# A change to a kernel

A Trainium2 kernel in Tile. Each change is traced through the code before it is run; then its result is given, and at the end why.

## The inputs

From the reference program:

~~~python
D_MODEL = 1024
BATCH = 1
SEQ = 128
DEPTH = 1
DEC_BATCH = 1
DEC_SEQ = 512
PAST_LEN = 256
GRID_W = 64
ML_HEADS = 4
ML_HEAD_DIM = D_MODEL // ML_HEADS
ML_WIDTH = ML_HEADS * ML_HEAD_DIM
DA_HEADS = 8
DA_HEAD_DIM = D_MODEL // (2 * DA_HEADS)
DA_V_DIM = 2 * DA_HEAD_DIM
DA_QK_WIDTH = 2 * DA_HEADS * DA_HEAD_DIM
DA_WIDTH = DA_HEADS * DA_V_DIM
D_FF = 2816
N_MOD = 9
N_GATE_COLS = 4 * ML_HEADS
CHUNK = 128
Q_BLOCK = 128
ROPE_BASE = 10000.0
EPS = 1e-6
IN_SIZES = (ML_WIDTH, ML_WIDTH, ML_WIDTH, ML_WIDTH, N_GATE_COLS,
            DA_QK_WIDTH, DA_QK_WIDTH, DA_WIDTH, D_MODEL, D_MODEL)
D_IN = 4 * ML_WIDTH + N_GATE_COLS + 2 * DA_QK_WIDTH + DA_WIDTH + 2 * D_MODEL
kernel_name = 'diffusion_hybrid_mlstm_diffattn_step'
~~~

The reference program's inputs, by name, type and shape:

~~~text
x_prompt: float32 [1, 128, 1024]
x_sample: float32 [1, 512, 1024]
c: float32 [1, 1024]
cache_k: float32 [1, 1, 256, 8, 2, 64]
cache_v: float32 [1, 1, 256, 8, 128]
state_C: float32 [1, 1, 2, 4, 256, 256]
state_n: float32 [1, 1, 2, 4, 256]
state_m: float32 [1, 1, 2, 4]
c_ctx: float32 [1024]
w_ada: float32 [1, 1024, 9216]
b_ada: float32 [1, 9216]
g_norm: float32 [1, 3, 1024]
ffn1_w1: float32 [1, 1024, 2816]
ffn1_w3: float32 [1, 1024, 2816]
ffn1_w2: float32 [1, 2816, 1024]
ffn2_w1: float32 [1, 1024, 2816]
ffn2_w3: float32 [1, 1024, 2816]
ffn2_w2: float32 [1, 2816, 1024]
w_in: float32 [1, 1024, 9232]
b_gate: float32 [1, 16]
g_qn: float32 [1, 64]
g_kn: float32 [1, 64]
lam_q1: float32 [1, 64]
lam_k1: float32 [1, 64]
lam_q2: float32 [1, 64]
lam_k2: float32 [1, 64]
g_sub: float32 [1, 128]
g_mh: float32 [1, 4, 256]
w_br_m: float32 [1, 1024, 1024]
w_br_d: float32 [1, 1024, 1024]
w_out: float32 [1, 1024, 1024]
~~~

## The kernel

This version passes the check below. Parts that the changes do not touch are left out, as marked.

~~~python
from contextlib import ExitStack
import concourse.bass as bass
import concourse.tile as tile
from concourse import mybir
from concourse._compat import with_exitstack
F32 = mybir.dt.float32
F32R = mybir.dt.float32r
BF16 = mybir.dt.bfloat16
AF = mybir.ActivationFunctionType
ALU = mybir.AluOpType
AX = mybir.AxisListType
PSUM = bass.MemoryType.PSUM
DRAM = bass.MemoryType.DRAM
D = 1024
F = 2816
NS = 512
NP = 128
T = NS + NP
HALF = T // 2
KT = D // 128
FB = F // 256
# ... lines 22 to 26 left out
def tile_trunk(ctx: ExitStack, tc: tile.TileContext, a: dict):
    nc = tc.nc
    act = nc.scalar.activation
    vec = nc.vector
    pool_e = nc.gpsimd
    def tt(eng, out, in0, in1, op):
        return eng.tensor_tensor(out=out, in0=in0, in1=in1, op=op)
    def stt(out, in0, scalar, in1, op0, op1):
        return vec.scalar_tensor_tensor(out=out, in0=in0, scalar=scalar, in1=in1, op0=op0, op1=op1)
# ... lines 36 to 40 left out
    def mm(*args, **kw):
# ... lines 42 to 48 left out
    cp = ctx.enter_context(tc.tile_pool(name="const", bufs=1))
# ... lines 50 to 52 left out
    dp = ctx.enter_context(tc.tile_pool(name="scratch", bufs=1, space=DRAM))
    in_order = [True]
    def dma(out, in_):
        ins = nc.sync.dma_start(out=out, in_=in_)
        if in_order[0]:
            tc.keep_in_program_order(ins)
        return ins
    def load(pool, shape, src, **kw):
        t = pool.tile(shape, F32, **kw)
        dma(t, src)
        return t
    right = ExitStack()
    ntmp = right.enter_context(tc.tile_pool(name="ntmp", bufs=1, side="right"))
    def residual():
        stack = ExitStack()
        pool = stack.enter_context(tc.tile_pool(name="x1", bufs=1, side="right", reuse_waits="tile"))
# ... lines 69 to 71 left out
    for hf in range(2):
# ... lines 73 to 81 left out
    scale = cp.tile([128, 3, KT, 2], F32, name="scale")
# ... lines 83 to 88 left out
    def half(hf):
        return slice(hf * HALF, (hf + 1) * HALF)
    def load_raw(src):
        return load(rawp, [128, 2048], src, tag="raw", name="raw")
# ... lines 93 to 97 left out
    def split_w(src, pool=None, tag="w"):
# ... lines 99 to 103 left out
        mm(ps, lh, rh, start=first, stop=False)
        mm(ps, lh, rl, start=False, stop=False)
        mm(ps, ll, rh, start=False, stop=last)
    class Banks:
        def __init__(self, pool):
            self.pool, self.order = pool, list(range(8))
        def tile(self, shape, dtype, tag, name):
            i = self.order.pop(0)
            self.order.append(i)
            return self.pool.tile(shape, dtype, tag=f"b{i}", name=name)
# ... lines 114 to 117 left out
    def rstd_of(pool, ss, inv_n, shape, tag, bufs=1, ytag=None, ybufs=1):
# ... lines 119 to 123 left out
        act(y, t, AF.Exp, scale=-0.5)
        newton_rsqrt(y, v, t)
        return y
    class Stats:
        def __init__(self, x, hf, tmp, places=None):
# ... lines 129 to 131 left out
        def add(self, d):
# ... lines 133 to 148 left out
            ps = psum.tile([128, 512], F32, tag="mm", name="ps_ss")
# ... lines 150 to 152 left out
    def norm_apply(x, n, m_shift, hf, d, rs, hH, hL, place, by_act):
        cs = half(hf)
# ... lines 155 to 158 left out
        for s0, s1, j in SEGS[hf]:
            c = slice(s0 - cs.start, s1 - cs.start)
            sh, sc = shift[:, d, j : j + 1], scale[:, n, d, j : j + 1]
# ... lines 162 to 164 left out
            else:
                stt(t[:, c], x[d][:, s0:s1], sc, rs[:, c], ALU.mult, ALU.mult)
                act(h, t[:, c], AF.Identity, bias=sh)
                ins = stt(hL[:, d, s0:s1], t[:, c], sh, h.bitcast(F32), ALU.add, ALU.subtract)
        if by_act:
            act(hH[:, d, cs], t, AF.Copy)
            ins = tt(vec, hL[:, d, cs], t, hH[:, d, cs].bitcast(F32), ALU.subtract)
# ... lines 172 to 177 left out
    def add_residual(x, ps, d, hf, gate):
        c0 = hf * HALF
        for s0, s1, j in SEGS[hf]:
            ins = stt(x[d][:, s0:s1], ps[:, s0 - c0 : s1 - c0], gate[:, d, j : j + 1], x[d][:, s0:s1], ALU.mult, ALU.add)
# ... lines 182 to 184 left out
    GROUPS = ((3, 7), (7, FB))
# ... lines 186 to 188 left out
        return psum.tile([128, 512], F32, tag="mm", name="ps_f")[:, :HALF]
    class Granule:
        def __init__(self, nk, fetch):
            self.nk, self.fetch = nk, fetch
        def load(self):
            self.raw = rawp.tile([128, 2048], F32, tag="raw", name="raw")[:, : 512 * self.nk].rearrange("p (k n) -> p k n", n=256)
            return self.fetch(self.raw)
        def two(self, pool, tag, n, bufs):
            return [pool.tile([128, n], F32R, tag=tag + c, name="w" + tag, bufs=bufs)[:, : n // 4 * self.nk] for c in "HL"]
        def parts(self, fp):
            nk, raw = self.nk, self.raw
            lo, hi = raw[:, :, 0:128], raw[:, :, 128:256]
            B, C = self.two(fp, "B", 1024, 2), self.two(fp, "C", 512, 3)
# ... lines 202 to 220 left out
    class Whole(Granule):
        def split(self, fp=None):
# ... lines 223 to 226 left out
            else:
                B, C = ([fp.tile([128, m], F32R, tag=tag + c, name="w" + tag, bufs=b) for c in "HL"] for tag, m, b in (("B", 1024, 2), ("C", 512, 3)))
# ... lines 229 to 238 left out
    class HalfStep:
# ... lines 240 to 257 left out
        def silu_tile(self, f, hf):
            return self.tmp.tile([128, HALF], F32, tag=("nsq", "nt")[f], name="s", bufs=2)
# ... lines 260 to 263 left out
        def operand_sums(self, pair):
# ... lines 265 to 291 left out
            ):
                f(i, r)
                if (f, i) == (low, S2):
                    behind = prev.ins
# ... lines 296 to 321 left out
        def copy_of(self, p, tag, bufs=1):
# ... lines 323 to 325 left out
        def products(self, work, between, then=(), behind=None, prepared=False):
# ... lines 327 to 332 left out
            for i, (gr, A, done, used) in enumerate(work):
                last = i + 1 == n
# ... lines 335 to 383 left out
        def add(self, p, u):
# ... lines 385 to 387 left out
        def up_done(self, b):
            box = {}
# ... lines 390 to 405 left out
        def fetch_w2(self, b0, b1, j):
            def f(raw):
                n = b1 - b0
                for h in range(2):
                    ins = dma(raw[:, h * n : (h + 1) * n], self.w2[b0:b1, :, h, 256 * j : 256 * j + 256].rearrange("b p n -> p b n"))
# ... lines 411 to 417 left out
        def run_whole(self, x, gate, final, between):
            work = self.up_work()
            down = [Whole(b1 - b0, self.fetch_w2(b0, b1, j)) for b0, b1 in PLAIN_GROUPS for j in range(4)]
            G = range(len(PLAIN_GROUPS))
            at = [[self.ops[i] for i in (A11, S1, S2, A12)], [self.ops[i] for i in (S4, A22, S3)], [self.ops[i] for i in (S1, S2)]]
            def fetch(q, i):
                b0, b1 = PLAIN_GROUPS[q]
                nc.gpsimd.dma_start(out=at[q][i][:, :, : b1 - b0].bitcast(F32), in_=self.g_dram[i, :, :, b0:b1, :])
# ... lines 426 to 428 left out
            for q, tag, nb in ((1, "gA", 4), (2, "SO", 4), (2, "gB", 3)):
                at[q].append(self.fp.tile([128, 2, nb, HALF], F32R, tag=tag, name="op"))
# ... lines 431 to 444 left out
            for q in G:
                last = q == G[-1]
# ... lines 447 to 462 left out
        def run(self, x, gate, final, behind=None):
# ... lines 464 to 469 left out
            def fetch(q, i, eng=nc.sync):
                b0, b1 = ((0, n), *GROUPS)[q]
                eng.dma_start(out=at[q][i][:, :, : b1 - b0].bitcast(F32), in_=self.g_dram[i, :, :, b0:b1, :])
# ... lines 473 to 489 left out
            last = [
# ... lines 491 to 495 left out
            for j in range(4):
                ahead = down[j + 2] if j < 2 else last[j - 2][0]
                loaded = ahead.load()
                with tc.issue_after(loaded):
                    for i in ((A11, S1), (S2, A12), (S3,), ())[j]:
                        fetch(1, i)
                if j < 3:
                    down[j + 1].split()
                else:
                    last[0][0].parts(self.fp)
                    last[0][0].sums()
                for hf in range(2):
                    for f in range(2):
# ... lines 509 to 514 left out
                        add_residual(x, p, 2 * j + f, hf, gate)
                    if j == 3:
                        for i in ((A22, S4), (A11, S1))[hf]:
                            fetch(1 + hf, i, nc.gpsimd)
            self.products(last, nothing, prepared=True)
    csil_dram = dp.tile([2, D], F32, name="csil_dram")
    class Two(list):
        def __getitem__(self, idx):
            return list.__getitem__(self, idx[1])
    class Columns:
        def __init__(self, n):
            self.todo, self.then, self.next, self.left = list(range(n)), {}, [], [8] * (n // 8)
        def place(self, n, csil, load, ahead=2):
# ... lines 528 to 534 stand in the diff
            self.n -= 1
            n, (raw, junk) = self.todo.pop(0), self.next.pop(0)
            ct = 16 + n
            with ExitStack() as st:
                if behind is not None:
                    st.enter_context(tc.issue_after(behind.ins))
                for v in range(2):
                    vec.tensor_tensor_reduce(
                        out=junk, in0=raw, in1=self.csil[:, v, :], op0=ALU.mult, op1=ALU.add, scale=1.0, scalar=0.0,
                        accum_out=mod[:, ct, v : v + 1],
                    )
            self.fetch()
            m = n // 8
            self.left[m] -= 1
            if self.left[m] == 0:
                j = slice(16 + 8 * m, 24 + 8 * m)
                tt(vec, mod[:, j, :], mod[:, j, :], b_ada[:, j, None].to_broadcast([128, 8, 2]), ALU.add)
                if m in self.then:
                    self.then[m]()
    x_dram = dp.tile([128, KT, T], F32, name="x_dram")
    hh2 = []
    stats = []
    with ExitStack() as ph:
        fp = ph.enter_context(tc.tile_pool(name="ffn1", bufs=1))
        psum = Banks(ph.enter_context(tc.tile_pool(name="ps1", bufs=1, space=PSUM)))
        small = fp.tile([128, 768], F32, tag="gA", name="small")
# ... lines 561 to 566 left out
        hs = HalfStep(1, fp, ntmp, psum, a["w1a"], a["w3a"], a["w2a"], FB)
        class Modulate:
            def __init__(self):
# ... lines 570 to 572 left out
                st = [Stats(x, hf, ntmp) for hf in range(2)]
# ... lines 574 to 578 left out
            def weights(self, w1, w3):
                W = [[wp.tile([128, 2048], F32R, tag="w" + t, name="wH") for t in "HL"] for _ in range(2)]
                raws = [rawp.tile([128, 2048], F32, tag="raw", name="raw") for _ in range(2)]
                for k in range(2):
                    cs = slice(1024 * k, 1024 * k + 1024)
# ... lines 584 to 590 left out
            def load(self, k):
                self.raw[k] = load(fp, [128, 2048], a["w_ada_k"][k], tag=("s1", "s2", "s4", "SO")[k % 4], name="raw_a")
            def product(self, k):
                raw = self.raw.pop(k)
                ps = psum.tile([128, 512], F32, tag="mm", name="ps_a")
# ... lines 596 to 608 left out
            def columns(self, k):
                row = self.row.pop(k)
                ps = psum.tile([128, 512], F32, tag="mm", name="ps_at")
# ... lines 612 to 644 left out
        psum.order = [6, 7]
# ... lines 646 to 648 left out
        psum.order = list(range(6))
        ps = {u: [acc_tile(psum) for _ in range(2)] for u in units}
        psum.order = [6, 7]
# ... lines 652 to 662 left out
        psum.order = [6, 7, 0, 1, 2, 3, 4, 5]
# ... lines 664 to 673 left out
        ada_p = ada.enter_context(tc.tile_pool(name="ada", bufs=1, side="right", reuse_waits="tile"))
        csil = ada_p.tile([128, 2, D], F32, name="csil")
# ... lines 676 to 678 left out
        junk = ada_p.tile([128, D], BF16, name="junk")
        columns = Columns(56)
        columns.then = {
            0: lambda: ts(half_m[:, 0], m_of(2), 0.5, ALU.mult), 2: lambda: scale_of(1, 4), 5: lambda: scale_of(2, 7),
            6: lambda: ts(half_m[:, 1], m_of(8), 0.5, ALU.mult),
        }
        def load_columns(src):
            raw = ada_p.tile([128, D], F32, tag="raw", name="raw_a", bufs=2)
            nc.gpsimd.dma_start(out=raw, in_=src)
            return raw, junk
        columns.place(8, csil, load_columns)
        box = {}
        def modulation(i, at):
            if i < 20:
                if 2 <= i < 18 and at and i % 2 == 0:
                    columns.tile(hs.at_vec)
# ... lines 695 to 699 left out
            elif i < 28:
                if (i, at) == (20, 0):
                    natural_log_exp()
                    def room(tag, dtype=F32):
                        n, bufs = {"B": (1024, 2), "C": (512, 3)}[tag[0]]
                        return fp.tile([128, n], dtype, tag=tag, name="ada", bufs=bufs)
                    csil = Two(room("BH") for _ in range(2))
                    for v in range(2):
                        nc.sync.dma_start(out=csil[:, v, :], in_=csil_dram[v].partition_broadcast(128))
                    junk = room("CH")[:, :].bitcast(BF16)
                    def load_columns(src):
                        raw = room("BL")
                        nc.gpsimd.dma_start(out=raw, in_=src)
                        return raw, junk
                    columns.place(16, csil, load_columns)
                columns.tile(hs.at_vec)
# ... lines 716 to 728 left out
        def norm2(psum, hf, place=lambda d: ntmp.tile([128, HALF], F32, tag="nt", name="nt", bufs=2)):
            rs = stats[hf].rstd(psum)
            for d in range(KT):
                ins = norm_apply(x, 1, 3, hf, d, rs, *hh2, place, hf == 0 or d % 2 == 0)
# ... lines 733 to 742 left out
        p = psum.tile([128, 512], F32, tag="mm", name="ps_t")
# ... lines 744 to 749 left out
        ps = [psum.tile([128, 512], F32, tag="mm", name="ps_t")[:, :256] for _ in jobs]
# ... lines 751 to 757 left out
    def feat_unit(psum, w, mt, hf, evac, z=None):
        cs = half(hf)
        p = psum.tile([128, 512], F32, tag="mm", name="ps_p")
# ... lines 761 to 769 left out
    class Fill:
# ... lines 771 to 773 left out
        def granule(self, src, units, ready=lambda: True):
# ... lines 775 to 796 left out
        def slot(self, least=1, weight=1.0):
            self.due += self.rate * weight
            while not self.blocked() and (least > 0 or self.due > 1.4):
                self.one()
                least -= 1
        def begin(self, src, units):
            i = 0
            while i < len(self.q) and self.q[i][2] is not None:
                i += 1
            w = split_w(src)
            return [lambda u=u: u[1](w) for u in units]
        def drain(self):
            while self.q:
# ... lines 810 to 812 left out
    def feat_units(psum, evac, z=None):
        return [
            (3.3, lambda w, mt=mt, hf=hf: feat_unit(psum, w, mt, hf, evac, z)) for mt in range(2) for hf in range(2)
        ]
    aT_dram = dp.tile([128, KT, T], F32, name="aT_dram")
    zT_dram = dp.tile([128, KT, T], F32, name="zT_dram")
    v_dram = dp.tile([4, 128, 5, 256], F32, name="v_dram")
    o_dram = dp.tile([128, KT, T], F32, name="o_dram")
    gm_dram = dp.tile([128, KT, T], F32, name="gm_dram")
    gd_dram = dp.tile([128, KT, T], F32, name="gd_dram")
    qq_dram = dp.tile([128, 2, T], F32, name="qq_dram")
    nm_dram = dp.tile([64, T], F32, name="nm_dram")
    dc_dram = dp.tile([64, 5], F32, name="dc_dram")
    mix = ctx.enter_context(ExitStack())
    gq_p = mix.enter_context(tc.tile_pool(name="mlgate", bufs=1))
# ... lines 828 to 836 stand in the diff
        wgH = ap.tile([128, KT, 128], F32R, tag="kH", name="wgH")
        wgL = ap.tile([128, KT, 128], F32R, tag="kL", name="wgL")
        act(wgH, raw, AF.Copy)
        tt(vec, wgL, raw, wgH.bitcast(F32), ALU.subtract)
        ps = ps_s.tile([128, 1536], F32, tag="sc", name="ps_g")
        def step(hf, k):
            cs = half(hf)
            mm3(ps[:, 512 * hf : 512 * hf + HALF], wgH[:, k, :], wgL[:, k, :], hH[:, k, cs], hL[:, k, cs], k == 0, k == KT - 1)
        return ps, step
    def gate_rows(pair, ps):
        places = [(t, i, pair(t, i, "rows")) for t, i in (("q", 1), ("k", 1), ("q", 2), ("k", 2), ("q", 3), ("k", 3))]
# ... lines 848 to 850 left out
        for hf in range(2):
            cs = half(hf)
            p = ps[:, 512 * hf : 512 * hf + HALF]
            act(fg[:, cs], p[0:64], AF.Identity, bias=b_g[0:64])
            act(ig[:, cs], p[64:128], AF.Identity, bias=b_g[64:128])
# ... lines 856 to 861 left out
        act(e, e, AF.Exp, scale=-1.0)
        act(e, e, AF.Ln, bias=1.0)
        stt(lf, fg, 0.0, e, ALU.min, ALU.subtract)
        vec.tensor_tensor_scan(out=b[0:4], data0=keep[0:4], data1=lf[0:4], initial=0.0, op0=ALU.mult, op1=ALU.add)
        vec.tensor_tensor_scan(out=b[32:36, ::-1], data0=keep[32:36, ::-1], data1=lf[32:36, ::-1], initial=0.0, op0=ALU.mult, op1=ALU.add)
# ... lines 867 to 916 left out
        for i0, n in ((0, 4), (4, 1)):
            p = psum.tile([128, 4, 128], F32, tag="mm", name="ps_c")
# ... lines 919 to 932 left out
        vec.tensor_reduce(out=ss, in_=sq.rearrange("p t (g d) -> p (t g) d", d=64), axis=AX.X, op=ALU.add)
# ... lines 934 to 979 left out
    class Head:
# ... lines 981 to 987 left out
        def pack_q(self):
            hs = slice(self.h * 128, (self.h + 1) * 128)
# ... lines 990 to 993 left out
        def pack_k(self):
            hs = slice(self.h * 128, (self.h + 1) * 128)
# ... lines 996 to 1001 left out
                p = psum.tile([128, 2, 2, 128], F32R, tag="mm", name="ps_qkT")
# ... lines 1003 to 1029 left out
            s = ps_s.tile([128, 1536], F32, tag="sc", name="sc")
# ... lines 1031 to 1059 left out
        def turn(self, qi):
# ... lines 1061 to 1063 left out
            for k0 in range(0, nk, 4):
                n = min(4, nk - k0)
                p = psum.tile([128, 4, 128], F32, tag="mm", name="ps_wT")
                for k in range(n):
                    tr(p[:, k, :], p0[:, (k0 + k) * 128 : (k0 + k + 1) * 128], ident)
                if k0 == 0:
                    act(wT[:, :n, :], p[:, :n, :], AF.Copy)
# ... lines 1071 to 1073 left out
        def values(self, qi):
            wT, rc = self.s.pop(qi)
            nk = 6 if qi < 4 else 1
            p = psum.tile([128, 512], F32, tag="mm", name="ps_o")
            p = p[:, :128]
            for k in range(nk):
                kk = k if qi < 4 else 6
                mm(p, wT[:, k, :], v_tok[self.pr][:, kk, self.h * 128 : (self.h + 1) * 128], start=k == 0, stop=k == nk - 1)
            ts(self.ao[:, qi, :], p, rc[:, 0:1], ALU.mult)
        def finish_norm(self):
            ao = self.ao
            sq = ap.tile([128, 5, 128], F32, tag="asq", name="asq")
            act(sq, ao, AF.Square)
            ss = ap.tile([128, 5], F32, tag="ass", name="ass")
            vec.tensor_reduce(out=ss, in_=sq, axis=AX.X, op=ALU.add)
            rs = rstd_of(ap, ss, 1.0 / 128, [128, 5], "ao")
# ... lines 1090 to 1097 stand in the diff
            nc.sync.dma_start(out=aT_dram[:, self.hd, :], in_=aT)
    (src_q, e_q), (src_k, e_k) = project_q(0), project_k(0)
    e_q, e_k = e_q(), e_k()
    w_q = split_w(src_q)
    with tc.issue_after(stats[1].at_act.ins), tc.issue_after(stats[1].at_vec.ins):
        w_k = split_w(src_k)
    def norm2_second(k):
        if k == 2:
            box["normed"] = norm2(psum, 1, lambda d: ap.tile([128, 768], F32, tag=("p0", "wT")[d % 2], name="nt", bufs=2)[:, :HALF])
    tok_group(psum, [(w_q, 0, e_q), (w_q, 1, e_q)], norm2_second)
    tok_group(psum, [(w_k, 0, e_k), (w_k, 1, e_k)], lambda k: None)
    with tc.issue_after(box["normed"]):
        ps_g, gate_step = gate_products()
    b_g = load(ap, [128, 1], a["b_gate"], name="b_g")
    m0 = load(ap, [64, 1], a["state_m"], name="m0")
    tab0 = ap.tile([128, 4, 4, 64], F32, tag="pk", name="tab0", bufs=2)
    cosT, sinT, lamv = tab0[:, 0], tab0[:, 1], tab0[:, 2]
    g_q, g_k = (load(ap, [128, 64], a[n].partition_broadcast(128), name=n) for n in ("g_qn", "g_kn"))
    with tc.issue_after(box["normed"]):
# ... lines 1117 to 1119 left out
        gs = load(ap, [128, 1], a["g_sub"], name="gs")
        ts(gs, gs, 1.0 - LAM_INIT, ALU.mult)
        ldot = ap.tile([128, 2], F32, name="ldot")
        for i in range(2):
            vec.tensor_tensor_reduce(
                out=tab0[:, 3, i, :], in0=lamv[:, 2 * i, :], in1=lamv[:, 2 * i + 1, :], op0=ALU.mult, op1=ALU.add,
                scale=1.0, scalar=0.0, accum_out=ldot[:, i : i + 1],
# ... lines 1127 to 1130 left out
        stt(nlam, lexp[:, 1:2], -LAM_INIT, lexp[:, 0:1], ALU.add, ALU.subtract)
        tabs = []
        for nm, g in (("q", g_q), ("k", g_k)):
            A = ap.tile([128, 4, 64], F32, name="ropeA" + nm)
            B = ap.tile([128, 4, 64], F32, name="ropeB" + nm)
            gsw = tab0[:, 3, 2, :]
            tt(vec, A, cosT, g[:, None, :].to_broadcast([128, 4, 64]), ALU.mult)
            vec.tensor_copy(gsw.rearrange("p (h s j) -> p h s j", s=2, j=16), g.rearrange("p (h s j) -> p h s j", s=2, j=16)[:, :, ::-1, :])
            tt(vec, B, sinT, gsw[:, None, :].to_broadcast([128, 4, 64]), ALU.mult)
            tabs.append((A, B, g))
    tok_group(psum, [(w_q, i, e_q) for i in (2, 3, 4)], lambda k: None)
    heads = [Head(hd) for hd in range(8)]
    heads[0].pack_q()
    tok_group(psum, [(w_k, i, e_k) for i in (2, 3, 4)], lambda k: None)
    for k in range(KT):
        for hf in range(2):
            gate_step(hf, k)
    x_stack.close()
    right.close()
    def o_evac(h):
        def f(p, mt, hf):
            t = ap.tile([128, HALF], F32, tag="stage", name="stage", bufs=2)
            ts(t, p, -43.0, ALU.max)
            act(t, t, AF.Exp, scale=-1.0)
            nc.sync.dma_start(out=o_dram[:, 2 * h + mt, half(hf)], in_=t)
        return f
    def gate_evac(pool, dst, g):
        def f(p, mt, hf):
            t = pool.tile([128, HALF], F32, tag="stage", name="stage", bufs=2)
# ... lines 1160 to 1168 stand in the diff
        return [pair(tag, i, name) for i in range(4)]
    src_v, e_v = project_v(0)
    fill.granule(src_v, tok_units(psum, e_v()))
    fill.prefetch(0)
    fill.granule(a["w_mo"][0], feat_units(psum, o_evac(0)))
    fill.granule(a["w_gm"][0], feat_units(psum, gate_evac(ap, gm_dram, 0)))
    gates = gate_rows(pair, ps_g)
    next(gates)
    fill.one()
# ... lines 1178 to 1188 left out
    def load_columns(src):
        t = pair("q", 2, "raw_a").rearrange("p a t -> p (a t)")[:, :D]
        junk = pair("k", 2, "junk").rearrange("p a t -> p (a t)")[:, : D // 2].bitcast(BF16)
        dma(t, src)
        return t, junk
    def place_columns():
        csil = Two(p.tile([128, D], F32, tag=t, name="csil") for p, t in ((q_pool, "q3"), (k_pool, "k3")))
# ... lines 1196 to 1213 left out
    for hd in range(8):
# ... lines 1215 to 1236 left out
        for qi in range(5):
# ... lines 1238 to 1243 left out
            elif hd in (1, 2, 3) and qi < 3:
                columns.tile()
# ... lines 1246 to 1263 left out
        if hd < 7:
            N = heads[hd + 1]
            N.queries()
            state["keyed"] = hd + 1
# ... lines 1268 to 1270 left out
            if odd:
                src, evac = project_v(pr + 1)
                for n, u in enumerate(fill.begin(src, tok_units(psum, evac()))):
                    u()
                    if n in (0, 1):
                        N.keys(n)
            else:
                N.keys(0)
                fill.slot()
                N.keys(1)
                fill.slot(2)
            late = H.finish
        else:
            fill.slot()
            H.values(4)
            H.finish_norm()
            fill.one()
            fill.one()
            fill.drain()
# ... lines 1290 to 1296 stand in the diff
    def load_columns(src):
        t = rawp.tile([128, 2048], F32, tag="raw", name="raw_a")
        dma(t[:, :D], src)
# ... lines 1300 to 1308 stand in the diff
            fill.granule(a["w_gm"][g], feat_units(psum, gate_evac(mp, gm_dram, g)))
        fill.granule(a["w_gd"][g], feat_units(psum, gate_evac(mp, gd_dram, g)))
# ... lines 1311 to 1332 stand in the diff
            tok = slice(i * 128, (i + 1) * 128)
            p = psum.tile([128, 512], F32, tag="mm", name="ps_k")
            for dt in range(2):
                tr(p[:, dt * 128 : (dt + 1) * 128], k[:, dt, tok], ident)
            act(self.ktok[:, i, :], p[:, 0:256], AF.Copy)
            p = psum.tile([128, 512], F32, tag="mm", name="ps_st")
            p = p[:, :128]
            for dt in range(2):
# ... lines 1341 to 1347 stand in the diff
            va, hs, C = self.va, self.hs, self.C[d]
            p1 = psum.tile([128, 512], F32, tag="mm", name="ps_n1")
            p1 = p1[:, :258]
            mm(p1, self.P[:, i, d, :], va[:, i, :], start=True, stop=True)
            tok = slice(i * 128, (i + 1) * 128)
            num = p1
            if inter:
                p2 = psum.tile([128, 512], F32, tag="mm", name="ps_n2")
                p2 = p2[:, :258]
                for dt in range(2):
                    mm(p2, mqT[h][:, dt, tok], C[:, dt, :], start=dt == 0, stop=dt == 1)
                num = mp.tile([128, 258], F32, tag="num", name="num", bufs=3)
                act(num, p2, AF.Copy, scale=cols[:, i, 2, hd : hd + 1])
# ... lines 1361 to 1367 stand in the diff
                    new = mp.tile([128, 2, 258], F32, tag="N", name="Cn", bufs=1)
                for dt in range(2):
                    p3 = psum.tile([128, 512], F32, tag="mm", name="ps_u")
                    p3 = p3[:, :258]
                    mm(p3, self.ktok[:, i, dt * 128 : (dt + 1) * 128], wv_, start=True, stop=True)
                    if inter:
                        stt(new[:, dt, :], C[:, dt, :], decay[:, 32 * d + h, i : i + 1], p3, ALU.mult, ALU.add)
                    else:
                        act(new[:, dt, :], p3, AF.Copy)
                if inter:
                    self.C[d] = new
                else:
                    nc.sync.dma_start(out=a["new_c"][d, h], in_=new)
# ... lines 1381 to 1396 stand in the diff
            for i in range(5):
                junk = mp.tile([128, 256], F32, tag="hjunk", name="hjunk")
                act(junk, self.hs[:, i, :], AF.Square, accum_out=ss[:, i : i + 1])
            self.rs = rstd_of(mp, ss, 1.0 / 256, [128, 5], "hs")
        def finish(self, i):
            hs, so = self.hs, self.so
            stt(hs[:, i, :], hs[:, i, :], self.rs[:, i : i + 1], self.g, ALU.mult, ALU.mult)
            p = psum.tile([128, 512], F32, tag="mm", name="ps_hT")
            for dt in range(2):
                tr(p[:, dt * 128 : (dt + 1) * 128], hs[:, i, dt * 128 : (dt + 1) * 128], ident)
            tok = slice(i * 128, (i + 1) * 128)
            tt(vec, so[:, :, tok], p[:, 0:256].rearrange("p (a b) -> p a b", a=2), so[:, :, tok], ALU.mult)
            if self.h == 3:
                for dt in range(2):
                    z = zHL[6 + dt]
                    act(z[0][:, tok], so[:, dt, tok], AF.Copy)
                    tt(vec, z[1][:, tok], so[:, dt, tok], z[0][:, tok].bitcast(F32), ALU.subtract)
            elif i == 4:
                nc.sync.dma_start(out=zT_dram[:, 2 * self.h : 2 * self.h + 2, :], in_=so)
    def split_part(src, dst):
        act(dst[:, 0], src, AF.Copy)
        tt(vec, dst[:, 1], src, dst[:, 0].bitcast(F32), ALU.subtract)
        return dst[:, 0], dst[:, 1]
    aHL = []
    def attended():
        k = len(aHL)
        if k % 3 == 0:
            attended.raw = load(rawp, [128, min(3, KT - k), T], aT_dram[:, k : min(k + 3, KT), :], tag="raw", name="a_raw")
        if k < 4:
            t = k_pool.tile([128, 2, T], F32R, tag=f"k{k}", name="aHL")
        else:
            tag = ("ktok", "P", "va", "hs")[k - 4]
            t = mp.tile([128, 2, T], F32R, tag=tag, name="aHL", bufs=2)
        aHL.append(split_part(attended.raw[:, k % 3], t))
    box_ml = []
    mem = [Memory(h) for h in range(4)]
    mem[0].load()
    mem[0].load_c()
    fill.one()
    fill.one()
    for i in range(5):
        mem[0].prep(i)
        fill.slot(0, 0.5)
    for h in range(4):
# ... lines 1441 to 1447 stand in the diff
            for i in range(5):
# ... lines 1449 to 1456 stand in the diff
            if st[0] == 4 and st[1] == 0 and h < 3:
                mem[h + 1].load_c()
            m.cell(*st)
# ... lines 1460 to 1473 stand in the diff
    def gate_of(src, g, mt, hf, **kw):
        if (mt, hf) == (0, 0):
            sig[0] = load(shape=[128, 2, T], src=src[:, 2 * g : 2 * g + 2, :], name="sig", **kw)
            act(sig[0], sig[0], AF.Sigmoid)
# ... lines 1478 to 1494 stand in the diff
        act(zH[:, k], raw[:, k % 3], AF.Copy)
        tt(vec, zL[:, k], raw[:, k % 3], zH[:, k].bitcast(F32), ALU.subtract)
# ... lines 1497 to 1517 stand in the diff
            def f(p, mt, hf):
                cs = half(hf)
                t = gp.tile([128, HALF], F32, tag="ym", name="ym", bufs=3)
                tt(vec, t, p, gate_of(gm_dram, g, mt, hf, pool=gp, tag="sig", bufs=2), ALU.mult)
# ... lines 1522 to 1536 stand in the diff
        def __getitem__(self, idx):
            sl = idx[1]
            i, o = divmod(sl.start, 1024)
            return self.t[i][:, o : o + sl.stop - sl.start]
    W = [split_w(a["w_out"][g]) for g in range(2)]
    W.append(split_w(a["w_out"][2], fp, "w2"))
    raw = load_raw(a["w_out"][3])
    t = [q_pool.tile([128, 1024], F32R, tag=f"q{i}", name="wo") for i in range(4)]
    for i in range(2):
        r = raw[:, i * 1024 : (i + 1) * 1024]
        act(t[i], r, AF.Copy)
        tt(vec, t[2 + i], r, t[i].bitcast(F32), ALU.subtract)
    W.append((Halves(t[0], t[1]), Halves(t[2], t[3])))
    m5 = m_of(5)
    hs = HalfStep(2, None, tmp, psum, a["w1b"], a["w3b"], a["w2b"], GROUPS[0][0])
    st = [Stats(x, hf, tmp) for hf in range(2)]
    x2_dram = dp.tile([128, KT, T], F32, name="x2_dram")
    def out_units(hf):
        def evac(p, mt, hf):
            d = 2 * g + mt
            add_residual(x, p, d, hf, m5)
            nc.sync.dma_start(out=x2_dram[:, d, half(hf)], in_=x[d][:, half(hf)])
            st[hf].add(d)
        for g in range(4):
            for mt in range(2):
                feat_unit(psum, W[g], mt, hf, evac, yHL)
                if hf == 1 and (g, mt) == (0, 1):
                    normed(0)
    def normed(hf):
# ... lines 1566 to 1569 left out
        for d in range(KT):
# ... lines 1571 to 1577 left out
            ins = tt(vec, lo, xs, h.bitcast(F32), ALU.subtract)
        return ins.ins
    for hf in range(2):
# ... lines 1581 to 1584 left out
    hs.fp = ctx.enter_context(tc.tile_pool(name="ffn2", bufs=1, reuse_waits="tile"))
# ... lines 1586 to 1607 left out
    hs.run(
        lambda: x, half_m[:, 1], lambda d, hf: nc.sync.dma_start(out=a["y"][:, d, half(hf)], in_=x[d][:, half(hf)]),
        behind=summed,
# ... lines 1611 to 1615 left out
def lay_out(inputs):
# ... lines 1617 to 1620 left out
    def cols(w):
# ... lines 1622 to 1693 left out
    mask = np.zeros((128, 2, 128), f32)
# ... lines 1695 to 1723 left out
~~~

## The check

Each version is built for the chip and then run in the instruction-level simulator with its race detector on. The run must end, and the outputs must be finite and agree with the reference within bounds. A version can fail by a data race, a semaphore race, a deadlock, NaN or inf, wrong values, a read of memory that it has not written, or a refusal by the build. The simulator fills memory that was never written with NaN and refuses most reads of bytes that still belong to an earlier tile. Tile gives a tile its slot at its first write; tiles of one tag take their slots in the order in which the code first writes them, while other ready work may be reordered; a deadlock over slots is found when the kernel is built.

## Change 1, to the kernel above

~~~diff
--- before.py
+++ after.py
@@ -528,7 +528,7 @@
             self.n, self.csil, self.load, self.ahead = n, csil, load, ahead
             self.fetch()
         def fetch(self, ahead=0):
-            while len(self.next) < min(ahead or self.ahead, self.n):
+            while len(self.next) < min(ahead or self.ahead, self.n, len(self.todo)):
                 gi, i = divmod(self.todo[len(self.next)], 2)
                 self.next.append(self.load(a["w_ada_c"][gi, :, i]))
         def tile(self, behind=None):
@@ -828,9 +828,9 @@
     cols = gq_p.tile([128, 5, 4, 8], F32, name="cols")
     decay = gq_p.tile([128, 64, 5], F32, name="decay")
     att = ExitStack()
-    ap = att.enter_context(tc.tile_pool(name="att", bufs=1))
-    psum = att.enter_context(tc.tile_pool(name="ps2", bufs=5, space=PSUM))
-    ps_s = att.enter_context(tc.tile_pool(name="ps2s", bufs=1, space=PSUM))
+    ap = att.enter_context(tc.tile_pool(name="att", bufs=1, reuse_waits="tile"))
+    psum = att.enter_context(tc.tile_pool(name="ps2", bufs=5, space=PSUM, reuse_waits="tile"))
+    ps_s = att.enter_context(tc.tile_pool(name="ps2s", bufs=1, space=PSUM, reuse_waits="tile"))
     fill = Fill()
     def gate_products():
         raw = load(rawp, [128, KT, 128], a["w_g"], tag="raw", name="wg_raw")
@@ -1090,8 +1090,13 @@
             tt(vec, ao, ao, rs[:, :, None].to_broadcast([128, 5, 128]), ALU.mult)
         def finish(self):
             aT = ap.tile([128, T], F32, tag="asq", name="aT")
+            if self.hd == 7:
+                last = ps_s.tile([128, 1536], F32, tag="sc", name="ps_aT")
             for i0, n in ((0, 4), (4, 1)):
-                p = psum.tile([128, 4, 128], F32, tag="mm", name="ps_aT")
+                if self.hd < 7:
+                    p = psum.tile([128, 4, 128], F32, tag="mm", name="ps_aT")
+                else:
+                    p = last[:, i0 * 128 : (i0 + 4) * 128].rearrange("p (a b) -> p a b", a=4)
                 for i in range(n):
                     tr(p[:, i, :], self.ao[:, i0 + i, :], ident)
                 act(aT[:, i0 * 128 : (i0 + n) * 128], p.rearrange("p a b -> p (a b)")[:, : n * 128], AF.Copy, scale=gs)
@@ -1160,9 +1165,9 @@
             act(t, p, AF.Copy)
             nc.sync.dma_start(out=dst[:, 2 * g + mt, half(hf)], in_=t)
         return f
-    k_pool = ctx.enter_context(tc.tile_pool(name="mlk", bufs=1, side="right"))
+    k_pool = ctx.enter_context(tc.tile_pool(name="mlk", bufs=1, side="right", reuse_waits="tile"))
     queries_of = ExitStack()
-    q_pool = queries_of.enter_context(tc.tile_pool(name="mlq", bufs=1, side="right"))
+    q_pool = queries_of.enter_context(tc.tile_pool(name="mlq", bufs=1, side="right", reuse_waits="tile"))
     def pair(tag, i, name):
         return (k_pool if tag == "k" else q_pool).tile([128, 2, T], F32, tag=f"{tag}{i}", name=name)
     def pairs(tag, name):
@@ -1290,7 +1295,7 @@
             H.finish()
     att.close()
     cs = ExitStack()
-    cs_p = cs.enter_context(tc.tile_pool(name="csil", bufs=1, side="right"))
+    cs_p = cs.enter_context(tc.tile_pool(name="csil", bufs=1, side="right", reuse_waits="tile"))
     csil = cs_p.tile([128, 2, D], F32, name="csil")
     for v in range(2):
         nc.sync.dma_start(out=csil[:, v, :], in_=csil_dram[v].partition_broadcast(128))
@@ -1300,9 +1305,10 @@
         return t[:, :D], t[:, D : D + D // 2].bitcast(BF16)
     columns.place(24, csil, load_columns, 0)
     ml = ExitStack()
-    mp = ml.enter_context(tc.tile_pool(name="ml", bufs=1))
-    psum = ml.enter_context(tc.tile_pool(name="ps3", bufs=8, space=PSUM))
-    mask = load(mp, [128, 2, 128], a["mask"], name="mask")
+    mp = ml.enter_context(tc.tile_pool(name="ml", bufs=1, reuse_waits="tile"))
+    psum = ml.enter_context(tc.tile_pool(name="ps3", bufs=8, space=PSUM, reuse_waits="tile"))
+    mask = mp.tile([128, 2, 128], F32, name="mask")
+    nc.gpsimd.dma_start(out=mask, in_=a["mask"])
     fill.pace(1.4, 1)
     for g in range(1, 4):
         if g > 1:
@@ -1311,22 +1317,28 @@
     class Memory:
         def __init__(self, h):
             self.h = h
-        def load(self):
+        def load(self, behind=None):
             h = self.h
+            queue = nc.sync if h else nc.gpsimd
             self.va = mp.tile([128, 5, 258], F32, tag="va", name="va", bufs=2)
-            nc.sync.dma_start(out=self.va[:, :, 0:256], in_=v_dram[h])
+            queue.dma_start(out=self.va[:, :, 0:256], in_=v_dram[h])
             vec.memset(self.va[:, :, 256:257], 1.0)
             vec.memset(self.va[:, :, 257:258], 0.0)
             self.P = mp.tile([128, 5, 2, 128], F32, tag="P", name="P", bufs=2)
             for d in range(2):
-                nc.sync.dma_start(
+                queue.dma_start(
                     out=self.P[:, :, d, :], in_=nm_dram[32 * d + h].partition_broadcast(128).rearrange("p (c t) -> p c t", c=5)
                 )
-                tt(vec, self.P[:, :, d, :], self.P[:, :, d, :], mask[:, d, None, :].to_broadcast([128, 5, 128]), ALU.add)
+                with ExitStack() as st:
+                    if behind is not None:
+                        st.enter_context(tc.issue_after(behind.ins))
+                    tt(vec, self.P[:, :, d, :], self.P[:, :, d, :], mask[:, d, None, :].to_broadcast([128, 5, 128]), ALU.add)
             self.ktok = mp.tile([128, 5, 256], F32, tag="ktok", name="mktok", bufs=2)
             self.hs = mp.tile([128, 5, 256], F32, tag="hs", name="hs", bufs=2)
         def load_c(self):
-            self.C = [load(mp, [128, 2, 258], a["c_aug"][d, self.h], tag=f"C{d}", name="C", bufs=2) for d in range(2)]
+            self.C = [mp.tile([128, 2, 258], F32, tag=f"C{d}", name="C", bufs=2) for d in range(2)]
+            for d in range(2):
+                (nc.sync if self.h else nc.gpsimd).dma_start(out=self.C[d], in_=a["c_aug"][d, self.h])
         def prep(self, i):
             h = self.h
             q, k = mqT[h], mkT[h]
@@ -1341,7 +1353,7 @@
                 mm(p, k[:, dt, tok], q[:, dt, tok], start=dt == 0, stop=dt == 1)
             for d in range(2):
                 act(self.P[:, i, d, :], self.P[:, i, d, :], AF.Exp, bias=cols[:, i, 0, 4 * d + h : 4 * d + h + 1])
-            tt(vec, self.P[:, i], p[:, None, :].to_broadcast([128, 2, 128]), self.P[:, i], ALU.mult)
+            self.at_prep = tt(vec, self.P[:, i], p[:, None, :].to_broadcast([128, 2, 128]), self.P[:, i], ALU.mult)
         def cell(self, i, d, accumulate, inter, update):
             h = self.h
             hd = 4 * d + h
@@ -1361,7 +1373,7 @@
                 tt(vec, num, p1, num, ALU.add)
             if update:
                 wv_ = mp.tile([128, 258], F32, tag="wv", name="wv", bufs=2)
-                act(wv_, va[:, i, :], AF.Copy, scale=cols[:, i, 1, hd : hd + 1])
+                self.at_act = act(wv_, va[:, i, :], AF.Copy, scale=cols[:, i, 1, hd : hd + 1])
                 if inter:
                     new = mp.tile([128, 2, 258], F32, tag=f"C{d}", name="C", bufs=2)
                 else:
@@ -1381,16 +1393,18 @@
             den = mp.tile([128, 1], F32, tag="den", name="den", bufs=4)
             ts(den, num[:, 256:257], cols[:, i, 3, hd : hd + 1], ALU.max)
             stt(den, num[:, 256:257], -1.0, den, ALU.mult, ALU.max)
-            vec.reciprocal(den, den)
+            self.at_vec = vec.reciprocal(den, den)
             if accumulate:
-                stt(hs[:, i, :], num[:, 0:256], den, hs[:, i, :], ALU.mult, ALU.add)
+                self.at_vec = stt(hs[:, i, :], num[:, 0:256], den, hs[:, i, :], ALU.mult, ALU.add)
             else:
                 act(hs[:, i, :], num[:, 0:256], AF.Copy, scale=den)
         def gate(self):
             h = self.h
-            self.so = load(mp, [128, 2, T], o_dram[:, 2 * h : 2 * h + 2, :], tag="so", name="so")
-            act(self.so, self.so, AF.Ln, bias=1.0)
-            act(self.so, self.so, AF.Exp, scale=-1.0)
+            self.so = mp.tile([128, 2, T], F32, tag="so", name="so") if h < 3 else pair("q", 2, "so")
+            dma(self.so, o_dram[:, 2 * h : 2 * h + 2, :])
+            with tc.issue_after(self.at_act.ins):
+                act(self.so, self.so, AF.Ln, bias=1.0)
+                act(self.so, self.so, AF.Exp, scale=-1.0)
             self.g = load(mp, [128, 256], a["g_mh"][h].partition_broadcast(128), tag="g_mh", name="g_mh")
         def stats(self):
             ss = mp.tile([128, 5], F32, tag="hss", name="hss")
@@ -1441,7 +1455,7 @@
         m = mem[h]
         later = [[] for _ in range(10)]
         if h < 3:
-            mem[h + 1].load()
+            mem[h + 1].load(mem[h].at_prep)
             for i in range(5):
                 later[3 + i].append(lambda i=i: mem[h + 1].prep(i))
         if h > 0:
@@ -1449,8 +1463,8 @@
                 later[4 + i].append(lambda i=i: mem[h - 1].finish(i))
         if h == 3:
             for k in range(KT):
-                later[2 + k].append(attended)
-        later[9].append(m.gate)
+                later[k].append(attended)
+        later[9 if h < 3 else 4].append(m.gate)
         steps = [(s, 0, s >= 2, True, s < 3) if d == 0 else (3 - s, 1, s >= 2, True, s < 3) for s in range(4) for d in range(2)]
         steps += [(4, d, d == 1, False, True) for d in range(2)]
         for st, then in zip(steps, later):
@@ -1460,14 +1474,14 @@
             for f in then:
                 f()
             fill.slot(0)
-            if len(box_ml) % 4 == 0:
+            if len(box_ml) % 4 == 0 and len(box_ml) < 36:
                 columns.fetch(1)
-            elif len(box_ml) % 4 == 2:
-                columns.tile()
+            elif len(box_ml) % 4 == 2 and len(box_ml) < 36:
+                columns.tile(m.at_vec)
             box_ml.append(0)
         m.stats()
     fill.drain()
-    y1 = pairs("q", "y1")
+    y1 = {}
     zH, zL = hh_tiles(hp)
     zHL = [(zH[:, k], zL[:, k]) for k in range(KT)]
     sig = [None]
@@ -1478,17 +1492,24 @@
         return sig[0][:, mt, half(hf)]
     def d_evac(g):
         def f(p, mt, hf):
+            if (mt, hf) == (0, 0):
+                y1[g] = pair("q", g, "y1")
             t = gate_of(gd_dram, g, mt, hf, pool=mp, tag=("ktok", "P", "va", "hs")[g], bufs=2)
-            tt(vec, y1[g][:, mt, half(hf)], p, t, ALU.mult)
+            box["y"] = tt(vec, y1[g][:, mt, half(hf)], p, t, ALU.mult)
         return f
     for g in range(4):
         fill.granule(a["w_brd"][g], feat_units(psum, d_evac(g), aHL))
+    def load_columns(src):
+        t = mp.tile([128, 2, T], F32, tag="so", name="raw_a").rearrange("p a t -> p (a t)")[:, :D]
+        dma(t, src)
+        return t, mp.tile([128, 2, 258], F32, tag="N", name="junk").rearrange("p a t -> p (a t)")[:, : D // 2].bitcast(BF16)
+    columns.load, columns.ahead = load_columns, 1
+    columns.fetch()
     for i in range(5):
         fill.one()
         mem[3].finish(i)
-        columns.fetch((i + 1) % 2)
         if i % 2:
-            columns.tile()
+            columns.tile(box["y"])
     for k in range(6):
         if k % 3 == 0:
             raw = load(rawp, [128, 3, T], zT_dram[:, k : k + 3, :], tag="raw", name="z_raw")
@@ -1497,21 +1518,26 @@
     def drain_beside_columns():
         n = 0
         while fill.q:
-            columns.fetch((n + 1) % 2)
             fill.one()
             if n % 2 and columns.n:
-                columns.tile()
+                columns.tile(box["y"])
             n += 1
+    columns.n, n_left = columns.n - 8, 8
     drain_beside_columns()
     ml.close()
     mix.close()
-    psum = Banks(ctx.enter_context(tc.tile_pool(name="ps4", bufs=1, space=PSUM)))
-    tmp = ctx.enter_context(tc.tile_pool(name="tmp", bufs=1))
+    psum = Banks(ctx.enter_context(tc.tile_pool(name="ps4", bufs=1, space=PSUM, reuse_waits="tile")))
+    tmp = ctx.enter_context(tc.tile_pool(name="tmp", bufs=1, reuse_waits="tile"))
     out = ExitStack()
-    zp = out.enter_context(tc.tile_pool(name="yy", bufs=1))
-    x_pairs = pairs("k", "x")
-    x = [x_pairs[d // 2][:, d % 2, :] for d in range(KT)]
-    with tc.tile_pool(name="gate", bufs=1) as gp:
+    zp = out.enter_context(tc.tile_pool(name="yy", bufs=1, reuse_waits="tile"))
+    x_pairs = [pair("k", i, "x") for i in range(2)]
+    def load_columns(src):
+        t = pair("k", 3, "raw_a").rearrange("p a t -> p (a t)")[:, :D]
+        dma(t, src)
+        return t, pair("k", 2, "junk").rearrange("p a t -> p (a t)")[:, : D // 2].bitcast(BF16)
+    columns.load, columns.n = load_columns, n_left
+    columns.fetch()
+    with tc.tile_pool(name="gate", bufs=1, reuse_waits="tile") as gp:
         yH, yL = hh_tiles(zp)
         yHL = [(yH[:, k], yL[:, k]) for k in range(KT)]
         def m_evac(g):
@@ -1522,15 +1548,19 @@
                 tt(vec, t, t, y1[g][:, mt, cs], ALU.add)
                 d = 2 * g + mt
                 act(yH[:, d, cs], t, AF.Copy)
-                tt(vec, yL[:, d, cs], t, yH[:, d, cs].bitcast(F32), ALU.subtract)
+                box["y"] = tt(vec, yL[:, d, cs], t, yH[:, d, cs].bitcast(F32), ALU.subtract)
             return f
         for g in range(4):
             fill.granule(a["w_brm"][g], feat_units(psum, m_evac(g), zHL))
-        for g in range(4):
+        for g in range(2):
             nc.sync.dma_start(out=x_pairs[g], in_=x_dram[:, 2 * g : 2 * g + 2, :])
         drain_beside_columns()
     cs.close()
-    fp = out.enter_context(tc.tile_pool(name="out", bufs=1))
+    x_pairs += [pair("k", i, "x") for i in range(2, 4)]
+    x = [x_pairs[d // 2][:, d % 2, :] for d in range(KT)]
+    for g in range(2, 4):
+        nc.sync.dma_start(out=x_pairs[g], in_=x_dram[:, 2 * g : 2 * g + 2, :])
+    fp = out.enter_context(tc.tile_pool(name="out", bufs=1, reuse_waits="tile"))
     class Halves:
         def __init__(self, lo, hi):
             self.t = (lo, hi)
~~~

### Trace

1. Hunks in order.
- `fetch` adds `len(self.todo)` to its bound.
- `att`, `ps2`, `ps2s`, `mlk`, `mlq`, `csil`, `ml`, `ps3`, `ps4`, `tmp`, `yy`, `gate` and `out` gain `reuse_waits="tile"`.
- `Head.finish` for head 7 transposes into one `sc` tile.
- `mask`, `mem[0].load` and `mem[0].load_c` move to the gpsimd queue; the mask add gains `issue_after`.
- `gate` for h = 3 puts `so` in `q2` and runs at `later[4]`; `attended` moves from `later[2 + k]` to `later[k]`.
- Column work in the cell loop stops at 36, then moves to `so`/`N`, later to `k3`/`k2`.
- `y1` is made per g; x pairs 2 and 3 are made after `cs.close()`.

2. Head 7's transposes. `last[:, i0 * 128 : (i0 + 4) * 128]` gives columns 0:512, then 512:1024, of a 1536-column tile. Each part is 2 KiB, one bank, and `rearrange(... a=4)` fits both. In the second, n = 1: only block 0 is written, and the activation reads `[:, : n * 128]`, the same block. TensorE writes bank 1 for the second part, and ScalarE's read for the first part is of bank 0. By the Trainium skill's PSUM page, different banks do not collide. `sc` has one slot, and head 7's scores have been read before `H.finish()`. Nothing unwritten is read.

3. Are the column counts still right? `place(24, ..., 0)` sets n = 24 and ahead = 0. `fetch(1)` runs at `len(box_ml)` 0, 4, ..., 32, nine times, and `tile` at 2, 6, ..., 34, nine times. Within each `tile`, `self.fetch()` has bound min(0, ...) = 0. So n = 15 and `next` is empty. The new `load_columns` with ahead 1 fetches one. `tile` at i = 1 and 3 leaves n = 13 and one item in `next`. Then `columns.n - 8` gives 5.

4. First drain: four granules of four units are 16, less five `fill.one()` calls, so 11. Odd n are 1, 3, 5, 7, 9: five tiles. After the fifth, n = 0, so no fetch follows and `next` is empty. This takes one unit per `fill.one()`, whose body is left out. Then n = 8 and one fetch. 16 units give odd n 1 to 15, eight tiles. 9 + 2 + 5 + 8 = 24. `todo[len(self.next)]` is guarded by the new bound. All columns are finished before `m_of(5)` is taken.

5. The raw and junk sizes. `so` has 2 * 640 = 1280 floats, and 1024 are taken. `N` has 516 floats; 512 are taken, making 1024 BF16. `k3` and `k2` are pairs of 1280. Every tag here has one slot. The load after a `tile` comes after that tile's two reductions in code, so the old raw can be released first. The tile behind `box["y"]` needs that key: `d_evac` has set it in the units before i = 1, and it names an earlier vector instruction. No cycle follows.

6. `k2` and `k3` held `aHL[2]` and `aHL[3]`. Their readers are the `w_brd` units, drained before. x pairs 2 and 3 come only after the second drain, and `x` is built from all four. `x_pairs[g]` for g < 2 exists when it is loaded.

7. `y1[g] = pair("q", g, "y1")` is made at (0, 0), the first unit of each g. `mem[3].so` now lives in `q2`. `mem[3].finish(4)` is traced after five units, that is, g = 0 and one unit of g = 1. `y1[2]` is first written at unit 9. So `so` has had its last reader by then. In the other direction, `so` takes `q2` at step 4 of h = 3. `mqT[2]` is read by `mem[2].prep` and `mem[2].cell`, all earlier.

8. Attributes. `mem[h].at_prep` exists for h = 0 from the prep loop, and for later heads from `later[3 + i]` of the head before. `at_act` at step 4 has been set since s < 3 updates. `at_vec` is set in every cell. Each names an earlier instruction on the engine it orders.

9. `attended` one by one. k = 0 to 3 take `k0` to `k3`; `mkT[3]` was last read by `mem[3].prep(4)` at step 7 of h = 2. k = 4, 5, 6 take `ktok`, `P`, `va` at steps 4 to 6, where `mem[2]`'s copies are done with. k = 7 takes `hs` at step 7. Its two slots hold `mem[2].hs` and `mem[3].hs`, and `mem[2].finish(4)` at step 8 still reads the older one. The first write of `aHL[7]` therefore waits for instructions traced later. Do those need `aHL[7]`? `finish(4)` is a vector op, two transposes into `mm`, a multiply and the store of `so`; `attended` takes no PSUM and nothing else of theirs. Ready work may be reordered, so they go ahead of it.

10. The same question for `g_mh`, one slot. `gate` for h = 3 at step 4 loads `self.g`, while `mem[2].finish(1)` to `finish(4)` at steps 5 to 8 still read `mem[2].g`. The load waits for them; `dma` applies `keep_in_program_order` only while `in_order[0]` is set. The next visible `dma` load is `a_raw` for k = 6 at step 6. Only `attended` 6 and 7 use it, and the finishes do not. `tile` at 34 fetches nothing (bound 0), and the fetch at 36 is removed.

11. What else could close a cycle is a weight load for a `fill` unit traced after step 4. That unit's `mm` tile would precede `finish(3)`'s `mm` tile, and its matmul would wait for its weights. `Fill.one` and its prefetch are left out, so where the last granule's load is traced cannot be told. `fill.prefetch` suggests that it is ahead. The `w_brd` granules are queued only after `fill.drain()`, so theirs cannot come early.

12. The gpsimd loads. `v_dram` and `nm_dram` are tiles of a pool, so reads on another queue get waits on the writes. The skill's DMA page says queues give no order of themselves; the semaphores do. `mask` is written before the adds read it. GpSimd DMAs here go DRAM to SBUF with F32 on both sides, which is legal.

13. `reuse_waits="tile"` on more pools: existing pools use it. The printed lines show no access to a closed pool's tile: `aHL` and `csil` are drained before their pools close, and `y1` is in `mlq`.

14. Weighing. The counts close exactly, and names and sizes hold. The riskiest access is the early reuse of the single slot `g_mh` (and of `hs`) before the readers in code. It is closed by `mem[h - 1].finish(i)` needing no later load among those visible. If it fails, a build deadlock over slots is the likeliest form. A pass is the better forecast.

Verdict before the run: it passes the check (chance of passing: 68 in 100).

### Result

The version passed the check. It also gave the right result on a Trainium2 chip.

## Why change 1 passed

A near version read memory that it had not written, or went out of bounds:

~~~text
RuntimeError: Attempt to read data for sbuf tensor half_m_92 (id: 16) accessed memory that's uninitialized
~~~

From that version to this one (the hunks that bear on the fault; 4 others are left out):

~~~diff
--- before.py
+++ after.py
@@ -1473,12 +1475,12 @@
                 f()
             fill.slot(0)
-            if len(box_ml) % 4 == 0:
+            if len(box_ml) % 4 == 0 and len(box_ml) < 36:
                 columns.fetch(1)
-            elif len(box_ml) % 4 == 2:
+            elif len(box_ml) % 4 == 2 and len(box_ml) < 36:
                 columns.tile(m.at_vec)
             box_ml.append(0)
         m.stats()
     fill.drain()
-    y1 = pairs("q", "y1")
+    y1 = {}
     zH, zL = hh_tiles(hp)
     zHL = [(zH[:, k], zL[:, k]) for k in range(KT)]
@@ -1496,7 +1500,15 @@
     for g in range(4):
         fill.granule(a["w_brd"][g], feat_units(psum, d_evac(g), aHL))
+    def load_columns(src):
+        t = mp.tile([128, 2, T], F32, tag="so", name="raw_a").rearrange("p a t -> p (a t)")[:, :D]
+        dma(t, src)
+        return t, mp.tile([128, 2, 258], F32, tag="N", name="junk").rearrange("p a t -> p (a t)")[:, : D // 2].bitcast(BF16)
+    columns.load, columns.ahead = load_columns, 1
+    columns.fetch()
     for i in range(5):
         fill.one()
         mem[3].finish(i)
+        if i % 2:
+            columns.tile(box["y"])
     for k in range(6):
         if k % 3 == 0:
@@ -1511,11 +1523,5 @@
                 columns.tile(box["y"])
             n += 1
-    def load_columns(src):
-        t = mp.tile([128, 2, T], F32, tag="so", name="raw_a").rearrange("p a t -> p (a t)")[:, :D]
-        dma(t, src)
-        return t, mp.tile([128, 2, 258], F32, tag="N", name="junk").rearrange("p a t -> p (a t)")[:, : D // 2].bitcast(BF16)
-    columns.load, columns.ahead = load_columns, 1
-    columns.fetch()
-    columns.n, n_left = 5, columns.n - 5
+    columns.n, n_left = columns.n - 8, 8
     drain_beside_columns()
     ml.close()
~~~

`Memory` cells start with `columns.place(24, ...)`, and 24 column tiles must be computed before the end. The quota is easiest to break where `columns.n` is split between two drains.

This version spends nine tiles in the cell loop (`len(box_ml) < 36`), two in the `mem[3].finish` loop, five in the first drain and eight in the second: 24. `columns.n, n_left = columns.n - 8, 8` takes 13 to 5 and reserves exactly the eight odd trips of the second drain's 16 units.

The near version had ten tiles in the cell loop and none in the finish loop, which left 14. `columns.n, n_left = 5, columns.n - 5` reserved nine, but 16 units give only eight tiles. That totals 23.

One tile of the last group of eight stayed undone, so `self.left[m]` never reached 0. `then[6]`, the `ts(half_m[:, 1], ...)`, was likely never emitted, and `hs.run` reads `half_m[:, 1]`. This fits the message about `half_m_92`; the message names only the tensor, so the slice is inferred. The deciding rule comes from the code (`if self.left[m] == 0`), and the message confirms an unwritten read.

The trace in hindsight. The forecast was right. Steps 3 and 4 decided it: 9 + 2 + 5 + 8 = 24 recounts correctly, as do n = 15, 13, 5 and 8. Step 14 ranked early reuse of `g_mh` and `hs` as the riskiest place, yet the near version shows that the column quota was the fragile one, and the trace had already closed it. Steps 4 and 11 rested on the left-out body of `Fill.one`, and step 13 on unprinted behaviour of `reuse_waits`. The result settles step 11's doubt about a build deadlock and shows step 13's pools sound here, in the simulator and in the chip run reported.

To carry over. When background work with a fixed count is moved between loops, add up the trips that really run it in every loop and compare with the quota. Then check which write hangs on the last item, because one missed item drops that write silently.
